# A change to a kernel

A Trainium2 kernel in Tile. Each change is traced through the code before it is run; then its result is given, and at the end why.

## The inputs

From the reference program:

~~~python
D_MODEL = 2048
BATCH = 1
SEQ = 256
DEPTH = 1
MLA_HEADS = 16
MLA_Q_RANK = 512
MLA_KV_RANK = 256
MLA_NOPE_DIM = 128
MLA_ROPE_DIM = 64
MLA_V_DIM = 128
ROPE_THETA = 10000.0
SWA_Q_HEADS = 32
SWA_KV_HEADS = 4
SWA_HEAD_DIM = 64
SWA_GROUP = SWA_Q_HEADS // SWA_KV_HEADS
WINDOW = 128
BLOCK = 128
REL_BUCKETS = 32
REL_MAX_DIST = 128
D_FF = 5632
CONV_WIDTH = 3
N_BRANCHES = 2
EPS = 1e-6
MLA_WIDTH = MLA_HEADS * MLA_V_DIM
SWA_WIDTH = SWA_Q_HEADS * SWA_HEAD_DIM
SWA_KV_WIDTH = SWA_KV_HEADS * SWA_HEAD_DIM
IN_SPLITS = (MLA_Q_RANK, MLA_KV_RANK, MLA_ROPE_DIM, SWA_WIDTH, SWA_KV_WIDTH, SWA_KV_WIDTH, N_BRANCHES * D_MODEL)
IN_COLS = MLA_Q_RANK + MLA_KV_RANK + MLA_ROPE_DIM + SWA_WIDTH + 2 * SWA_KV_WIDTH + N_BRANCHES * D_MODEL
HEAD_DIM = 128
GRID_W = 64
Q_BLOCK = 128
A_Q_HEADS = 8
A_KV_HEADS = 2
A_GROUP = A_Q_HEADS // A_KV_HEADS
B_HEADS = 8
WIN_ROWS_MAX = 8
WIN_COLS = 16
A_WIDTH = A_Q_HEADS * HEAD_DIM
B_WIDTH = B_HEADS * HEAD_DIM
D_FF_2 = 4 * D_MODEL
def setup_inputs(seed=0):
    out = dict(first_inputs(seed))
    for name, value in second_inputs(seed + 1).items():
        if name != "x":
            out[name + "_2"] = value
    return out
def setup_inputs(seed=0):
    import zlib
    import numpy as np
    out = dict(_drawn_inputs(seed))
    spreads = {}
    factors = {'ffn_conv_b': 8.0,
     'q_norm_2': 8.0,
     'k_norm_2': 8.0,
     'pre_ple_norm_2': 7.006,
     'post_ple_norm_2': 2.73,
     'rel_pos_bias_2': 6.293}
    for name, (base, spread) in spreads.items():
        noise = np.random.default_rng([zlib.crc32(name.encode()), seed]).standard_normal(out[name].shape)
        drawn = base * np.exp(spread * noise) if base else spread * noise
        out[name] = __import__('jax').numpy.asarray(drawn.astype(out[name].dtype))
    for name, factor in factors.items():
        out[name] = (out[name] * factor).astype(out[name].dtype)
    return out
~~~

## The kernel

This version passes the check below. Parts that the changes do not touch are left out, as marked.

~~~python
import math
from contextlib import ExitStack
import numpy as np
import concourse.bass as bass
import concourse.tile as tile
from concourse import mybir
from concourse._compat import with_exitstack
F32 = mybir.dt.float32
F32R = mybir.dt.float32r
I32 = mybir.dt.int32
AF = mybir.ActivationFunctionType
ALU = mybir.AluOpType
AX = mybir.AxisListType
P = 128
T = 256
D = 2048
NEG = -1.0e30
EPS = 1e-6
MANUAL = {mybir.EngineType.Activation, mybir.EngineType.DVE}
GRID_W = 64
def _wst(w):
    k, n = w.shape
    kt, nt = k // P, n // P
    a = w.reshape(kt, P, nt, P).transpose(2, 1, 0, 3)
    if kt >= 8:
        return a.reshape(nt, P, kt // 8, 8 * P).transpose(0, 2, 1, 3).reshape(-1, P, 8 * P)
    g = 8 // kt
    return a.reshape(nt // g, g, P, kt * P).transpose(0, 2, 1, 3).reshape(-1, P, 8 * P)
def _act(w, nw, kp):
    k, n = w.shape
    a = w.reshape(k // P // kp, kp, P, n // nw, nw).transpose(3, 0, 2, 1, 4)
    return a.reshape(-1, P, kp * nw)
_SWA_PERM = [h for i in range(8) for h in (i, 8 + i)] + [h for i in range(8) for h in (16 + i, 24 + i)]
def _layout(inp):
    f = {k: np.asarray(v) for k, v in inp.items()}
    o = {}
    o["x"] = f["x"][0]
    o["xT"] = f["x"][0].reshape(T, 16, P).transpose(2, 1, 0)
    for k in ("norm_mix_post", "norm_ffn_post", "mla_q_norm", "mla_kv_norm", "q_norm_2", "k_norm_2",
              "post_mix_norm_2", "post_mlp_norm_2", "post_ple_norm_2"):
# ... lines 41 to 45 left out
    w = f["w_in"][0]
    o["w_cq"] = _act(w[:, 0:512], 512, 2)
    o["w_ckv"] = _act(w[:, 512:832], 320, 2)
    qs = w[:, 832:2880].reshape(D, 32, 64)[:, _SWA_PERM].reshape(D, D)
    o["w_qs"] = _wst(qs)
# ... lines 51 to 92 left out
    o["c_t5m"] = np.tile(np.where(valid, 0.0, NEG).astype(np.float32), (32, 1))
# ... lines 94 to 101 left out
    C = np.concatenate([np.cos(row), np.cos(row), np.cos(col), np.cos(col)], 1)
    S = np.concatenate([-np.sin(row), np.sin(row), -np.sin(col), np.sin(col)], 1)
# ... lines 104 to 108 left out
    o["c_win"] = np.tile(win, (1, 4))
    return {k: np.ascontiguousarray(v) for k, v in o.items()}
@with_exitstack
def two_blocks(ctx: ExitStack, tc: tile.TileContext, a, out):
    nc = tc.nc
    big = ctx.enter_context(tc.tile_pool(name="big", bufs=1))
    wp = ctx.enter_context(tc.tile_pool(name="wp", bufs=3))
    cst = ctx.enter_context(tc.tile_pool(name="cst", bufs=1))
    wk = ctx.enter_context(tc.tile_pool(name="wk", bufs=2))
    sm = ctx.enter_context(tc.tile_pool(name="sm", bufs=4))
    pmm = ctx.enter_context(tc.tile_pool(name="pmm", bufs=4, space=bass.MemoryType.PSUM))
    paux = ctx.enter_context(tc.tile_pool(name="paux", bufs=4, space=bass.MemoryType.PSUM))
    dr = ctx.enter_context(tc.tile_pool(name="dr", bufs=1, space=bass.MemoryType.DRAM))
    def tT(name, dt=F32R):
        return big.tile([P, 2, 16, T], dt, tag="T", name=name, bufs=3)
    def tA(name, shape=(P, 2, D)):
        return big.tile(list(shape), F32, tag="A", name=name, bufs=2)
    def tQ(name, shape=(P, D), dt=F32):
        return big.tile(list(shape), dt, tag="Q", name=name, bufs=2)
    def tS(name, shape, dt=F32):
        return big.tile(list(shape), dt, tag="S", name=name, bufs=2)
    def mm_ps(name):
        return pmm.tile([P, 512], F32, tag="mm", name=name)
    def aux_ps(name):
        return paux.tile([P, 512], F32, tag="aux", name=name)
    def small(n, name):
        return sm.tile([P, n], F32, tag=f"sm{n}", name=name)
    ident = cst.tile([P, P], F32, tag="ident", name="ident")
    nc.gpsimd.dma_start(out=ident, in_=a["c_ident"])
    def piece(ap, n, pool=False, into=None):
        st = wp.tile([P, n], F32, tag="wst", name="wst")
        nc.sync.dma_start(out=st, in_=ap)
        if into is None:
            hi = wp.tile([P, n], F32R, tag="whi", name="whi")
            lo = wp.tile([P, n], F32R, tag="wlo", name="wlo")
        else:
            hi, lo = into[:, 0, :n], into[:, 1, :n]
        nc.scalar.copy(hi, st)
        (nc.gpsimd if pool else nc.vector).tensor_tensor(out=lo, in0=st, in1=hi.bitcast(F32), op=ALU.subtract)
        return hi, lo
    def hold():
        t = tT("hold").rearrange("p a b q -> p (a b q)").rearrange("p (g s n) -> p g s n", g=4, s=2)
        return [t[:, g] for g in range(4)]
    def after(later, earlier):
        tc.add_manual_dep(later.ins, earlier.ins.name,
                          mybir.DependencyInfo(mybir.DependencyClass.NoSync, mybir.DependencyReason.DATA),
                          reason="issue order")
    def wst_head(name, kt, xT, evac):
        raw = {}
        def ev(pn, t, ps):
            raw[t] = wk.tile([P, 512], F32, tag="p", name="up0", bufs=3)
            nc.scalar.copy(raw[t], ps)
            if t == 1:
                for i in range(4):
                    tp = aux_ps("utp")
                    for u in range(2):
                        nc.tensor.transpose(tp[:, u * P:(u + 1) * P], raw[u][:, i * P:(i + 1) * P], ident)
                    evac(i, tp[:, :T])
        return act_head(name, 0, 512, kt, xT, ev)
    def act_head(name, pn, nw, kt, xT, evac):
        xh, xl = xT
        ps = [mm_ps(f"ps_{name}{pn}_{t}") for t in range(2)]
        w = {}
        def load(g, into=None):
            w[g] = piece(a[name][pn * (kt // 2) + g], 2 * nw, True, into)
        def mm(g, t):
            hi, lo = w[g]
            sl = slice(t * P, (t + 1) * P)
            for j in range(2):
                k = 2 * g + j
                wh, wl = hi[:, j * nw:(j + 1) * nw], lo[:, j * nw:(j + 1) * nw]
                sh, sx = xh[:, k, sl], xl[:, k, sl]
                nc.tensor.matmul(ps[t][:, :nw], lhsT=sh, rhs=wh, start=k == 0, stop=False)
                nc.tensor.matmul(ps[t][:, :nw], lhsT=sh, rhs=wl, start=False, stop=False)
                nc.tensor.matmul(ps[t][:, :nw], lhsT=sx, rhs=wh, start=False, stop=k == kt - 1)
        def done():
            for t in range(2):
                evac(pn, t, ps[t][:, :nw])
        return load, mm, done
    def act_tail(name, pn, nw, kp, kt, k0, k1, xT, koff, room, last, lag=3):
        xh, xl = xT
        ps = [mm_ps(f"ps_{name}{pn}_{t}") for t in range(2)]
        w = {}
        gs = list(range(k0 // kp, k1 // kp))
        seq = [(g, t) for g in gs[:-lag] for t in range(2)] + [(g, 0) for g in gs[-lag:]] + [None] + \
            [(g, 1) for g in gs[-lag:]]
        for q in seq:
            if q is None:
                yield 0, ps[0][:, :nw]
                continue
            g, t = q
            if t == 0:
                i = g - gs[-lag]
                w[g] = piece(a[name][pn * (kt // kp) + g], kp * nw, False, room[i] if i >= 0 else None)
            hi, lo = w[g]
            for j in range(kp):
                k = g * kp + j
                wh, wl = hi[:, j * nw:(j + 1) * nw], lo[:, j * nw:(j + 1) * nw]
                sh, sl = xh[:, k - koff, t * P:(t + 1) * P], xl[:, k - koff, t * P:(t + 1) * P]
                nc.tensor.matmul(ps[t][:, :nw], lhsT=sh, rhs=wh, start=k == k0, stop=False)
                nc.tensor.matmul(ps[t][:, :nw], lhsT=sh, rhs=wl, start=False, stop=False)
                m = nc.tensor.matmul(ps[t][:, :nw], lhsT=sl, rhs=wh, start=False, stop=k == k1 - 1)
        last.append(m)
        yield 1, ps[1][:, :nw]
    def wst_tiles(name, tiles, kt, xT, evac, base=0):
        xh, xl = xT
        if kt >= 8:
            for i in tiles:
                ps = mm_ps(f"ps_{name}{i}")
                for h in range(kt // 8):
                    hi, lo = piece(a[name][(i - base) * (kt // 8) + h], 8 * P)
                    for k in range(8):
                        kk = h * 8 + k
                        wh, wl = hi[:, k * P:(k + 1) * P], lo[:, k * P:(k + 1) * P]
                        nc.tensor.matmul(ps[:, :T], lhsT=wh, rhs=xh[:, kk], start=kk == 0, stop=False)
                        nc.tensor.matmul(ps[:, :T], lhsT=wh, rhs=xl[:, kk], start=False, stop=False)
                        nc.tensor.matmul(ps[:, :T], lhsT=wl, rhs=xh[:, kk], start=False, stop=kk == kt - 1)
                evac(i, ps[:, :T])
                yield
        else:
            g = 8 // kt
            for pc in range(len(tiles) // g):
                hi, lo = piece(a[name][pc], 8 * P)
                for j in range(g):
                    i = pc * g + j
                    ps = mm_ps(f"ps_{name}{i}")
                    for k in range(kt):
                        o = (j * kt + k) * P
                        wh, wl = hi[:, o:o + P], lo[:, o:o + P]
                        nc.tensor.matmul(ps[:, :T], lhsT=wh, rhs=xh[:, k], start=k == 0, stop=False)
                        nc.tensor.matmul(ps[:, :T], lhsT=wh, rhs=xl[:, k], start=False, stop=False)
                        nc.tensor.matmul(ps[:, :T], lhsT=wl, rhs=xh[:, k], start=False, stop=k == kt - 1)
                    evac(i, ps[:, :T])
                    yield
    def act_panels(name, panels, nw, kp, kt, k0, k1, xT, evac, koff=0):
        xh, xl = xT
        for pn in panels:
            ps = [mm_ps(f"ps_{name}{pn}_{t}") for t in range(2)]
            for g in range(k0 // kp, k1 // kp):
                hi, lo = piece(a[name][pn * (kt // kp) + g], kp * nw)
                jt = [(j, t) for j in range(kp) for t in range(2)]
                if (g + 1) * kp == k1:
                    jt.sort(key=lambda v: v[1])
                for j, t in jt:
                    k = g * kp + j
                    wh, wl = hi[:, j * nw:(j + 1) * nw], lo[:, j * nw:(j + 1) * nw]
                    if True:
                        sh, sl = xh[:, k - koff, t * P:(t + 1) * P], xl[:, k - koff, t * P:(t + 1) * P]
                        nc.tensor.matmul(ps[t][:, :nw], lhsT=sh, rhs=wh, start=k == k0, stop=False)
                        nc.tensor.matmul(ps[t][:, :nw], lhsT=sh, rhs=wl, start=False, stop=False)
                        nc.tensor.matmul(ps[t][:, :nw], lhsT=sl, rhs=wh, start=False, stop=k == k1 - 1)
            for t in range(2):
                evac(pn, t, ps[t][:, :nw])
            yield
    def act_first(panels, kt, xT):
        xh, xl = xT
        ps = [[mm_ps(f"ps_{name}{pn}_{t}") for t in range(2)] for name, pn, _, _ in panels]
        for g in range(kt // 2):
            for (name, pn, nw, _), pst in zip(panels, ps):
                hi, lo = piece(a[name][pn * (kt // 2) + g], 2 * nw, True)
                for j in range(2):
                    k = 2 * g + j
                    wh, wl = hi[:, j * nw:(j + 1) * nw], lo[:, j * nw:(j + 1) * nw]
                    for t in range(2):
                        sh, sl = xh[:, k, t * P:(t + 1) * P], xl[:, k, t * P:(t + 1) * P]
                        nc.tensor.matmul(pst[t][:, :nw], lhsT=sh, rhs=wh, start=k == 0, stop=False)
                        nc.tensor.matmul(pst[t][:, :nw], lhsT=sh, rhs=wl, start=False, stop=False)
                        nc.tensor.matmul(pst[t][:, :nw], lhsT=sl, rhs=wh, start=False, stop=k == kt - 1)
        for (_, pn, nw, evac), pst in zip(panels, ps):
            for t in range(2):
                evac(pn, t, pst[t][:, :nw])
    def run(gen):
        for _ in gen:
            pass
    def weave(main, filler, per):
        fl = iter(filler)
        acc = 0.0
        for _ in main:
            acc += per
            while acc >= 1:
                next(fl, None)
                acc -= 1
        for _ in fl:
            pass
    def rsqrt_steps(ss, n, cols, y):
        v = small(cols, "v")
        t = small(cols, "t")
        u = small(cols, "u")
        nc.vector.tensor_scalar(out=v, in0=ss, scalar1=1.0 / n, scalar2=EPS, op0=ALU.mult, op1=ALU.add)
        yield
        nc.vector.tensor_scalar(out=y.bitcast(I32), in0=v.bitcast(I32), scalar1=-0.5, scalar2=1597463007.0,
                                op0=ALU.mult, op1=ALU.add)
        nc.vector.tensor_scalar(out=u, in0=v, scalar1=-0.5, scalar2=None, op0=ALU.mult)
        yield
        for it in range(3):
            if cols <= 2:
                for c in range(cols):
                    s = slice(c, c + 1)
                    nc.vector.scalar_tensor_tensor(out=t[:, s], in0=y[:, s], scalar=y[:, s], in1=u[:, s],
                                                   op0=ALU.mult, op1=ALU.mult)
            else:
                nc.vector.tensor_tensor(out=t, in0=y, in1=y, op=ALU.mult)
                nc.vector.tensor_tensor(out=t, in0=t, in1=u, op=ALU.mult)
            yield
            nc.vector.scalar_tensor_tensor(out=y, in0=t, scalar=1.5, in1=y, op0=ALU.add, op1=ALU.mult)
            yield
    def rsqrt(ss, n, cols, out=None):
        y = small(cols, "y") if out is None else out
        run(rsqrt_steps(ss, n, cols, y))
        return y
    def gain(name, n=D):
        g = tQ(f"g_{name}", (P, n))
        nc.gpsimd.dma_start(out=g, in_=a[name].partition_broadcast(P))
        return g
    def split_to(hi, lo, src):
        nc.scalar.copy(hi, src)
        nc.vector.tensor_tensor(out=lo, in0=src, in1=hi.bitcast(F32), op=ALU.subtract)
    def transpose_split(src, n, hiT, loT, t):
        for g in range(0, n, 4):
            m = min(4, n - g)
            tp = aux_ps("tp")
            for j in range(m):
                nc.tensor.transpose(tp[:, j * P:(j + 1) * P], src[:, (g + j) * P:(g + j + 1) * P], ident)
            v = tp[:, :m * P].rearrange("p (j q) -> p j q", j=m)
            split_to(hiT[:, g:g + m, t * P:(t + 1) * P], loT[:, g:g + m, t * P:(t + 1) * P], v)
    def scaled_split(hT, k, src, g):
        nc.scalar.activation(hT[:, 0, k], src, AF.Copy, scale=g)
        nc.vector.scalar_tensor_tensor(out=hT[:, 1, k], in0=src, scalar=g, in1=hT[:, 0, k].bitcast(F32),
                                       op0=ALU.mult, op1=ALU.subtract)
    def row_squares(x, ss, t, cs=range(4)):
        for c in cs:
            junk = wk.tile([P, 512], F32, tag="p", name="junk", bufs=3)
            last = nc.scalar.activation(junk, x[:, t, c * 512:(c + 1) * 512], AF.Square,
                                        accum_out=ss[:, t, c:c + 1])
        return last
    def row_stats(ss, bc=True):
        s2 = small(2, "s2")
        nc.vector.tensor_reduce(out=s2, in_=ss, axis=AX.X, op=ALU.add)
        r = cst.tile([P, 2], F32, tag="r", name="r", bufs=2)
        rsqrt(s2, D, 2, out=r)
        if not bc:
            return r, None
        rp = aux_ps("rp")
        for t in range(2):
            nc.tensor.matmul(rp[:, t * P:(t + 1) * P], lhsT=r[:, t:t + 1].to_broadcast([P, P]), rhs=ident,
                             start=True, stop=True)
        R = tQ("R", (P, T))
        nc.vector.tensor_copy(R, rp[:, :T])
        return r, R
    class Residual:
        def __init__(self, x, y, ss, gi=None, hT=None):
            self.x, self.y, self.ss, self.gi, self.hT, self.r, self.tp = x, y, ss, gi, hT, {}, {}
        def norm(self, t):
            s1 = small(1, "s1")
            nc.vector.tensor_reduce(out=s1, in_=self.ss[:, t], axis=AX.X, op=ALU.add)
            yield
            self.r[t] = cst.tile([P, 1], F32, tag="rt", name="rt", bufs=4)
            yield from rsqrt_steps(s1, D, 1, self.r[t])
        def add(self, t, c):
            sl = slice(c * 256, (c + 1) * 256)
            nc.vector.scalar_tensor_tensor(out=self.x[:, t, sl], in0=self.y[:, t, sl], scalar=self.r[t],
                                           in1=self.x[:, t, sl], op0=ALU.mult, op1=ALU.add)
        def turn(self, t, c):
            tp = aux_ps("tp")
            for k in range(2):
                m = nc.tensor.transpose(tp[:, k * P:(k + 1) * P],
                                        self.x[:, t, (2 * c + k) * P:(2 * c + k + 1) * P], ident)
            h = self.hT[:, :, 2 * c:2 * c + 2, t * P:(t + 1) * P]
            for k in range(2):
                nc.scalar.activation(h[:, 0, k], tp[:, k * P:(k + 1) * P], AF.Copy,
                                     scale=gpre[:, self.gi, 2 * c + k:2 * c + k + 1])
            self.tp[t, c] = tp
            return m
        def rest(self, t, c):
            tp = self.tp.pop((t, c))
            h = self.hT[:, :, 2 * c:2 * c + 2, t * P:(t + 1) * P]
            for k in range(2):
                nc.vector.scalar_tensor_tensor(out=h[:, 1, k], in0=tp[:, k * P:(k + 1) * P],
                                               scalar=gpre[:, self.gi, 2 * c + k:2 * c + k + 1],
                                               in1=h[:, 0, k].bitcast(F32), op0=ALU.mult, op1=ALU.subtract)
    edr = dr.tile([4, 2, P, 512], F32, name="edr")
    last_act = []
    def embed(pn, room):
        pst = tS("pst", (P, 2, T))
        nc.gpsimd.dma_start(out=pst, in_=a["pT"])
        psp = tS("psp", (P, 2, 2, T), F32R)
        m = nc.scalar.copy(psp[:, 0], pst)
        if last_act:
            after(m, last_act[0])
        nc.vector.tensor_tensor(out=psp[:, 1], in0=pst, in1=psp[:, 0].bitcast(F32), op=ALU.subtract)
        hi, lo = piece(a["w_pp"][pn], 1024, True, room)
        ps = [mm_ps(f"ps_pp{pn}_{t}") for t in range(2)]
        def mm(prev):
            for t in range(2):
                for k in range(2):
                    wh, wl = hi[:, k * 512:(k + 1) * 512], lo[:, k * 512:(k + 1) * 512]
                    sh, sl = psp[:, 0, k, t * P:(t + 1) * P], psp[:, 1, k, t * P:(t + 1) * P]
                    m = nc.tensor.matmul(ps[t], lhsT=sh, rhs=wh, start=k == 0, stop=False)
                    if k == 0:
                        after(m, prev[t])
                    nc.tensor.matmul(ps[t], lhsT=sh, rhs=wl, start=False, stop=False)
                    nc.tensor.matmul(ps[t], lhsT=sl, rhs=wh, start=False, stop=k == 1)
        def done():
            for t in range(2):
                e = wk.tile([P, 512], F32, tag="pT", name="pe")
                nc.scalar.copy(e, ps[t])
                nc.gpsimd.dma_start(out=edr[pn, t], in_=e)
        return mm, done
    def boundary(tail, ev, pn_e, res, head, x, bc=True):
        name, pn, nw, kp, kt, k0, k1, xT, koff = tail
        add, turn, rest = res.add, res.turn, res.rest
        room = hold()
        emm, edone = embed(pn_e, room[3])
        last = []
        it = act_tail(name, pn, nw, kp, kt, k0, k1, xT, koff, room, last)
        t, ps = next(it)
        load, mm, done = head()
        with tc.manual_schedule(engines=MANUAL):
# ... lines 427 to 431 left out
            add(0, 1)
            t, ps = next(it)
            ev(pn, t, ps)
            turn(0, 0)
# ... lines 436 to 438 left out
            def bulk():
                add(0, 2)
                turn(0, 2)
                yield
                rest(0, 0)
                load(3, room2[0])
                yield
                for c in range(3, 6):
                    add(0, c)
                    turn(0, c)
                    yield
                    rest(0, c - 2)
                    yield
            room2 = hold()
            weave(res.norm(1), bulk(), 1.0)
            ss = cst.tile([P, 2, 4], F32, tag="ss", name="ssx", bufs=2)
            sq = iter([(0, 0), (0, 1), (1, 0), (0, 2), (1, 1), (0, 3)])
            plan = """m00 a10 r04 l4 m10 a11 r05 m20 r10 a06 m01 l5 m30 r11 a12 m11 m40 r06 a07 l6 r12 m21
                      m50 e a13 r07 l7 m60 a14 r13 m31 s s m70 a15 r14 m41 s s a16 r15 m51 s a17 r16 m61 s
                      r17 m71"""
            for op in plan.split():
                if op[0] == "m":
                    mm(int(op[1]), int(op[2]))
                elif op[0] == "a":
                    add(int(op[1]), int(op[2]))
                    turn(int(op[1]), int(op[2]))
                elif op[0] == "r":
                    rest(int(op[1]), int(op[2]))
                elif op[0] == "l":
                    g = int(op[1])
                    load(g, room2[g - 3] if g < 7 else None)
                elif op[0] == "e":
                    edone()
                else:
                    t, c = next(sq)
                    row_squares(x, ss, t, [c])
            last_act[:] = [row_squares(x, ss, 1, [2, 3])]
        r, R = row_stats(ss, bc)
        return r, R, done
    def stats(tag):
        return cst.tile([P, 2, 4], F32, tag="ss", name=f"ss{tag}", bufs=2)
    gpre = cst.tile([P, 5, 16], F32, tag="gpre", name="gpre")
    nc.scalar.dma_start(out=gpre, in_=a["g_pre"])
    xT = tA("xT", (P, 16, T))
    x = tA("x")
    hT = tT("hT")
    hp = (hT[:, 0], hT[:, 1])
    for c in range(8):
        nc.scalar.dma_start(out=xT[:, 2 * c:2 * c + 2], in_=a["xT"][:, 2 * c:2 * c + 2])
        for k in (2 * c, 2 * c + 1):
            scaled_split(hT, k, xT[:, k], gpre[:, 0, k:k + 1])
    for t in range(2):
        nc.gpsimd.dma_start(out=x[:, t], in_=a["x"][t * P:(t + 1) * P, :])
    ss1 = stats("x")
    for t in range(2):
        row_squares(x, ss1, t)
    r1, R1 = row_stats(ss1)
    causal = cst.tile([P, T], F32, tag="mask", name="causal")
    nc.gpsimd.dma_start(out=causal, in_=a["c_causal"])
    rk = cst.tile([P, 2, T], F32, tag="tab", name="rk")
    rope = rk[:, 0].rearrange("p (t c d) -> p t c d", t=2, c=2)
    krT = rk[:, 1]
    nc.gpsimd.dma_start(out=rope, in_=a["c_rope"])
    relt = wk.tile([32, 32], F32, tag="p", name="relt", bufs=3)
    nc.gpsimd.dma_start(out=relt, in_=a["rel_table"])
    t5 = wk.tile([32, 384], F32, tag="p", name="t5", bufs=3)
    nc.gpsimd.dma_start(out=t5, in_=a["c_t5"])
    t5m = wk.tile([32, 384], F32, tag="pT", name="t5m")
    nc.gpsimd.dma_start(out=t5m, in_=a["c_t5m"])
    bps = aux_ps("bps")
    nc.tensor.matmul(bps[:32, :384], lhsT=relt, rhs=t5, start=True, stop=True)
    bsb = wk.tile([32, 384], F32, tag="bias", name="bsb")
    nc.vector.tensor_tensor(out=bsb, in0=bps[:32, :384], in1=t5m, op=ALU.add)
    bdr = dr.tile([32, 384], F32, name="bdr")
    nc.gpsimd.dma_start(out=bdr, in_=bsb)
    sink = cst.tile([P, 32], F32, tag="sink", name="sink")
    nc.gpsimd.dma_start(out=sink, in_=a["swa_sinks"].partition_broadcast(P))
    nsink = cst.tile([P, 32], F32, tag="nsink", name="nsink")
    nc.vector.tensor_scalar(out=nsink, in0=sink, scalar1=-1.0, scalar2=None, op0=ALU.mult)
    cqT = tQ("cqT", (P, 2, 4, T), F32R)
    ckvT = tS("ckvT", (P, 2, 2, T), F32R)
    def latent_norm(ps, n, gt, dst, t):
        junk = wk.tile([P, 512], F32, tag="p", name="junk", bufs=3)
        ss = small(1, "s1")
        nc.scalar.activation(junk[:, :n], ps, AF.Square, scale=r1[:, t:t + 1], accum_out=ss)
        r = rsqrt(ss, n, 1)
        nc.vector.tensor_tensor(out=r, in0=r, in1=r1[:, t:t + 1], op=ALU.mult)
        cn = wk.tile([P, 512], F32, tag="pT", name="cn")
        nc.vector.scalar_tensor_tensor(out=cn[:, :n], in0=ps, scalar=r, in1=gt, op0=ALU.mult, op1=ALU.mult)
        transpose_split(cn, n // P, dst[:, 0], dst[:, 1], t)
    gq = wk.tile([P, 512], F32, tag="bias", name="gq")
    nc.gpsimd.dma_start(out=gq, in_=a["mla_q_norm"].partition_broadcast(P))
    gkv = wk.tile([P, 256], F32, tag="bias", name="gkv")
    nc.gpsimd.dma_start(out=gkv, in_=a["mla_kv_norm"].partition_broadcast(P))
    def ev_cq(pn, t, ps):
        latent_norm(ps, 512, gq, cqT, t)
    def ev_ckv(pn, t, ps):
        latent_norm(ps[:, :256], 256, gkv, ckvT, t)
        kr = wk.tile([P, 64], F32, tag="bias", name="kr")
        nc.scalar.activation(kr, ps[:, 256:320], AF.Copy, scale=r1[:, t:t + 1])
        t1 = wk.tile([P, 2, 64], F32, tag="p", name="kr1", bufs=3)
        t2 = wk.tile([P, 2, 64], F32, tag="pT", name="kr2")
        nc.vector.tensor_tensor(out=t1[:, 0], in0=kr, in1=rope[:, t, 0], op=ALU.mult)
        nc.vector.tensor_tensor(out=t2[:, 0, :32], in0=kr[:, 32:], in1=rope[:, t, 1, :32], op=ALU.mult)
        nc.vector.tensor_tensor(out=t2[:, 0, 32:], in0=kr[:, :32], in1=rope[:, t, 1, 32:], op=ALU.mult)
        nc.vector.tensor_tensor(out=t1[:, 0], in0=t1[:, 0], in1=t2[:, 0], op=ALU.add)
        nc.vector.tensor_copy(t1[:, 1], t1[:, 0])
        tp = aux_ps("krtp")
        nc.tensor.transpose(tp[:, :P], t1.rearrange("p a b -> p (a b)"), ident)
        nc.vector.tensor_copy(krT[:, t * P:(t + 1) * P], tp[:, :P])
    act_first([("w_cq", 0, 512, ev_cq), ("w_ckv", 0, 320, ev_ckv)], 16, hp)
    def rev(v):
        return v.rearrange("p (b q) -> p b q", b=2)[:, :, ::-1]
    def fwd(v):
        return v.rearrange("p (b q) -> p b q", b=2)
    qs = tA("qs", (P, 16, T))
    kvs = tS("kvs", (P, 2, 2, T))
    def ev_ks(i, ps):
        nc.vector.tensor_tensor(out=kvs[:, 0, i], in0=ps, in1=R1, op=ALU.mult)
    def ev_vs(pn, t, ps):
        nc.scalar.activation(kvs[:, 1, t], ps, AF.Copy, scale=r1[:, t:t + 1])
    def ev_qs(i, ps):
        nc.vector.scalar_tensor_tensor(out=rev(qs[:, i]), in0=fwd(ps), scalar=0.125, in1=fwd(R1),
                                       op0=ALU.mult, op1=ALU.mult)
    run(wst_tiles("w_ks", range(2), 16, hp, ev_ks))
    run(act_panels("w_vs", [0], 256, 4, 16, 0, 16, hp, ev_vs))
    run(wst_tiles("w_qs", range(16), 16, hp, ev_qs))
    gT = tT("gT", F32).rearrange("p a b q -> p (a b) q")
    def ev_gate(i, ps):
        nc.vector.tensor_tensor(out=gT[:, i], in0=ps, in1=R1, op=ALU.mult)
    def swa():
        st = {}
        def scores(i):
            bt = wk.tile([P, 2, T], F32, tag="bias", name="bt")
            for e in range(2):
                src = bdr[2 * i + e:2 * i + e + 1, :]
                nc.gpsimd.dma_start(out=bt[:, e], in_=bass.AP(tensor=src.tensor, offset=src.offset,
                                                             ap=[[1, P], [1, T]]))
            kt = i // 8
            nm = small(4, "nm")
            den = small(4, "den")
            pp = []
            for e in range(2):
                po = e * 64
                sc = aux_ps("sc")
                nc.tensor.matmul(sc[:, 0:128], lhsT=qs[po:po + 64, i, 0:128], rhs=kvs[po:po + 64, 0, kt, 0:128],
                                 start=True, stop=True)
                nc.tensor.matmul(sc[:, 128:384], lhsT=qs[po:po + 64, i, 128:256], rhs=kvs[po:po + 64, 0, kt, :],
                                 start=True, stop=True)
                p = wk.tile([P, 512], F32, tag="p", name="p", bufs=3)
                h = 2 * i + e
# ... lines 590 to 595 left out
                for b, (c0, c1) in enumerate(((0, 128), (128, 384))):
                    nc.scalar.activation(p[:, c0:c1], p[:, c0:c1], AF.Exp, scale=-1.0,
                                         bias=nm[:, 2 * e + b:2 * e + b + 1],
                                         accum_out=den[:, 2 * e + b:2 * e + b + 1])
                pp.append(p)
            es = small(4, "es")
            for e in range(2):
                h = 2 * i + e
                nc.scalar.activation(es[:, 2 * e:2 * e + 2], nm[:, 2 * e:2 * e + 2], AF.Exp, bias=sink[:, h:h + 1])
            nc.vector.tensor_tensor(out=den, in0=den, in1=es, op=ALU.add)
            nc.vector.reciprocal(den, den)
# ... lines 607 to 611 left out
        def pv(i):
            pp = st.pop(i)
            po_ = aux_ps("pv")
            for e in range(2):
# ... lines 616 to 618 left out
                pT = wk.tile([P, 512], F32, tag="pT", name="pT")
                if e == 0:
                    nc.vector.tensor_copy(pT[:, :384], tp[:, :384])
                else:
                    nc.scalar.copy(pT[:, :384], tp[:, :384])
                kvh = 2 * (i // 8) + e
                oo = po_[e * 64:(e + 1) * 64]
                nc.tensor.matmul(oo[:, 0:256], lhsT=kvs[:, 1, 0, kvh * 64:(kvh + 1) * 64], rhs=pT[:, 0:256],
                                 start=True, stop=False)
                nc.tensor.matmul(oo[:, 128:256], lhsT=kvs[:, 1, 1, kvh * 64:(kvh + 1) * 64], rhs=pT[:, 256:384],
                                 start=False, stop=True)
            nc.scalar.copy(fwd(qs[:, i]), rev(po_[:, :T]))
        for i in range(16 + 1):
            if i < 16:
                scores(i)
            yield
            if i >= 1:
                pv(i - 1)
            yield
    weave(swa(), wst_tiles("w_gate", range(32), 16, hp, ev_gate), 1.0)
    osT = tT("osT")
    for i in range(16):
# ... lines 641 to 647 left out
    def ev_qn(i, ps):
        nc.scalar.copy(qn[:, i], ps)
    def ev_kn(i, ps):
        nc.vector.tensor_copy(kn[:, i], ps)
    def ev_va(pn, t, ps):
        nc.scalar.copy(va[:, t, pn * 512:(pn + 1) * 512], ps)
    def ev_qr(pn, t, ps):
        t1 = wk.tile([P, 8, 64], F32, tag="p", name="qr1", bufs=3)
        t2 = wk.tile([P, 8, 64], F32, tag="pT", name="qr2")
# ... lines 657 to 666 left out
        for j in range(4):
            nc.tensor.transpose(tp[:, j * P:(j + 1) * P], tf[:, j * P:(j + 1) * P], ident)
        nc.scalar.copy(qr[:, pn * 4:pn * 4 + 4, t * P:(t + 1) * P], tp.rearrange("p (j q) -> p j q", j=4))
    run(act_panels("w_qr", range(2), 512, 2, 4, 0, 4, cqp, ev_qr))
    run(wst_tiles("w_qn", range(16), 4, cqp, ev_qn))
# ... lines 672 to 676 left out
    def mla():
        st = {}
        def scores(h):
            po = (h % 2) * 64
            sc = aux_ps("sc")
            for c0, c1, q0, kn_ in ((0, 128, 0, 128), (128, 384, 128, 256)):
                nc.tensor.matmul(sc[:, c0:c1], lhsT=qn[:, h, q0:q0 + 128], rhs=kn[:, h, :kn_],
                                 start=True, stop=False)
                nc.tensor.matmul(sc[:, c0:c1], lhsT=qr[po:po + 64, h // 2, q0:q0 + 128], rhs=krT[po:po + 64, :kn_],
                                 start=False, stop=True)
            p = wk.tile([P, 512], F32, tag="p", name="p", bufs=3)
            nm = small(2, "nm2")
            den = small(2, "den2")
            for b, (c0, c1, m0) in enumerate(((0, 128, 128), (128, 384, 0))):
                nc.vector.tensor_tensor_reduce(out=p[:, c0:c1], in0=sc[:, c0:c1], in1=causal[:, m0:], scale=-msc,
                                               scalar=1.0e30, op0=ALU.add, op1=ALU.min, accum_out=nm[:, b:b + 1])
                nc.scalar.activation(p[:, c0:c1], p[:, c0:c1], AF.Exp, scale=-1.0, bias=nm[:, b:b + 1],
                                     accum_out=den[:, b:b + 1])
            nc.vector.reciprocal(den, den)
# ... lines 696 to 699 left out
        def pv(h):
            p = st.pop(h)
            tp = aux_ps("ptp")
            for j in range(3):
                nc.tensor.transpose(tp[:, j * P:(j + 1) * P], p[:, j * P:(j + 1) * P], ident)
            pT = wk.tile([P, 512], F32, tag="pT", name="pT")
            nc.scalar.copy(pT[:, :384], tp[:, :384])
            po = aux_ps("pv")
            nc.tensor.matmul(po[:, 0:256], lhsT=va[:, 0, h * P:(h + 1) * P], rhs=pT[:, 0:256], start=True, stop=False)
            nc.tensor.matmul(po[:, 128:256], lhsT=va[:, 1, h * P:(h + 1) * P], rhs=pT[:, 256:384],
                             start=False, stop=True)
            nc.vector.tensor_copy(qn[:, h], po[:, :T])
        for h in range(17):
            if h < 16:
                scores(h)
            if h >= 1:
                pv(h - 1)
            yield
    def ev_swa(i, ps):
        nc.vector.tensor_tensor(out=gT[:, 16 + i], in0=ps, in1=gT[:, 16 + i], op=ALU.mult)
# ... lines 720 to 724 left out
    def ev_mla(i, ps):
        m = wk.tile([P, T], F32, tag="p", name="m", bufs=3)
        nc.vector.tensor_tensor(out=m, in0=ps, in1=gT[:, i], op=ALU.mult)
        nc.gpsimd.tensor_tensor(out=m, in0=m, in1=gT[:, 16 + i], op=ALU.add)
        split_to(mT[:, 0, i], mT[:, 1, i], m)
# ... lines 730 to 733 left out
    y = tA("y")
    ss = stats("a")
    def make_ev(y, ss, g, acc, last):
        def ev(pn, t, ps):
            sl = slice(pn * 512, (pn + 1) * 512)
            if not last:
                if acc:
                    nc.vector.tensor_tensor(out=y[:, t, sl], in0=ps, in1=y[:, t, sl], op=ALU.add)
                else:
                    nc.scalar.copy(y[:, t, sl], ps)
                return
            junk = wk.tile([P, 512], F32, tag="p", name="junk", bufs=3)
            if acc:
                nc.vector.tensor_tensor(out=y[:, t, sl], in0=ps, in1=y[:, t, sl], op=ALU.add)
                nc.scalar.activation(junk, y[:, t, sl], AF.Square, accum_out=ss[:, t, pn:pn + 1])
                nc.gpsimd.tensor_tensor(out=y[:, t, sl], in0=y[:, t, sl], in1=g[:, sl], op=ALU.mult)
            else:
                nc.scalar.activation(junk, ps, AF.Square, accum_out=ss[:, t, pn:pn + 1])
                nc.vector.tensor_tensor(out=y[:, t, sl], in0=ps, in1=g[:, sl], op=ALU.mult)
        return ev
    g = gain("norm_mix_post")
    ev = make_ev(y, ss, g, False, True)
    mp = (mT[:, 0], mT[:, 1])
    run(act_panels("w_out", range(3), 512, 2, 16, 0, 16, mp, ev))
    hT = tT("hT2")
    hp = (hT[:, 0], hT[:, 1])
    up_ev = {}
    r2, R2, up_done = boundary(("w_out", 3, 512, 2, 16, 0, 16, mp, 0), ev, 0, Residual(x, y, ss, 1, hT),
                               lambda: wst_head("w_up_f", 16, hp, lambda i, ps: up_ev[0](i, ps)), x)
    cw = cst.tile([P, 3, 44], F32, tag="cw", name="cw")
    nc.gpsimd.dma_start(out=cw, in_=a["conv_w"])
    cb = cst.tile([P, 44], F32, tag="cb", name="cb")
    nc.gpsimd.dma_start(out=cb, in_=a["conv_b"])
    y = tA("yf")
    ss = stats("b")
    g = gain("norm_ffn_post")
    def ffn_up(blk, gt, base):
        hold = {}
        def ev(i, ps):
            j = i // 2
            if i % 2 == 0:
                av = wk.tile([P, T], F32, tag="pT", name="av")
                nc.vector.tensor_tensor(out=av, in0=ps, in1=R2, op=ALU.mult)
                c = wk.tile([P, T], F32, tag="p", name="c", bufs=3)
                nc.scalar.activation(c, av, AF.Identity, bias=cb[:, j:j + 1], scale=cw[:, 2, j:j + 1])
                nc.vector.scalar_tensor_tensor(out=c[:, 1:], in0=av[:, :T - 1], scalar=cw[:, 1, j:j + 1],
                                               in1=c[:, 1:], op0=ALU.mult, op1=ALU.add)
# ... lines 781 to 784 left out
                hold[j] = c
            else:
                c = hold.pop(j)
                nc.vector.tensor_tensor(out=c, in0=ps, in1=c, op=ALU.mult)
                split_to(gt[:, 0, j - base], gt[:, 1, j - base], c)
        lo = 2 * blk[0]
        if lo == 0:
            up_ev[0] = ev
            up_done()
            lo = 4
        run(wst_tiles("w_up", range(lo, 2 * blk[1]), 16, hp, ev, base=4))
    def down(name, kt, blk, gt, y, ss, g, first, last):
        ev = make_ev(y, ss, g, not first, last)
        gp = (gt[:, 0], gt[:, 1])
        run(act_panels(name, range(3 if last else 4), 512, 2, kt, blk[0], blk[1], gp, ev, koff=blk[0]))
        return (name, 3, 512, 2, kt, blk[0], blk[1], gp, blk[0]), ev
    def blocked_ffn(blocks, up, dn_name, kt, y, ss, g):
        gts = {}
        for b, blk in enumerate(blocks):
            gts[b] = tT("gb")
            up(blk, gts[b], blk[0])
            if b >= 1:
                down(dn_name, kt, blocks[b - 1], gts.pop(b - 1), y, ss, g, b == 1, False)
        b = len(blocks) - 1
        return down(dn_name, kt, blocks[b], gts.pop(b), y, ss, g, False, True)
    tail, ev = blocked_ffn([(0, 16), (16, 32), (32, 44)], ffn_up, "w_down", 44, y, ss, g)
    hT = tT("hT3")
    hp = (hT[:, 0], hT[:, 1])
# ... lines 813 to 815 left out
    win = cst.tile([P, T], F32, tag="mask", name="win")
    nc.gpsimd.dma_start(out=win, in_=a["c_win"])
    axial = cst.tile([P, 2, 2, P], F32, tag="tab", name="axial")
# ... lines 819 to 827 left out
    ssq = cst.tile([P, 2, 10], F32, tag="ssq", name="ssq")
    def ev_qkva(pn, t, ps):
# ... lines 830 to 834 left out
        junk = wk.tile([P, 512], F32, tag="p", name="junk", bufs=3)
# ... lines 836 to 843 left out
    def rope_a(t):
# ... lines 845 to 849 left out
        for h0, nh in ((0, 4), (4, 4), (8, 2)):
            v = rv[:, h0:h0 + nh]
            t1 = wk.tile([P, 4, P], F32, tag="p", name="ra1", bufs=3)
            t2 = wk.tile([P, 4, P], F32, tag="pT", name="ra2")
# ... lines 854 to 869 left out
    def ev_qkb(i, ps):
        if i < 8:
            nc.vector.scalar_tensor_tensor(out=rev(qb[:, i]), in0=fwd(ps), scalar=hsc, in1=fwd(R3),
                                           op0=ALU.mult, op1=ALU.mult)
        else:
            nc.vector.tensor_tensor(out=kb[:, i - 8], in0=ps, in1=R3, op=ALU.mult)
    def ev_vb(pn, t, ps):
        nc.scalar.activation(vb[:, t, pn * 512:(pn + 1) * 512], ps, AF.Copy, scale=r3[:, t:t + 1])
    oT = tT("oT")
    def attend(h, q, k, v, bias, dst):
# ... lines 880 to 882 left out
        p = wk.tile([P, 2, T], F32, tag="p", name="p", bufs=3)
# ... lines 884 to 902 left out
        for kt in range(2):
            for b in range(2):
                nc.tensor.transpose(tp[:, (kt * 2 + b) * P:(kt * 2 + b + 1) * P], p[:, b, kt * P:(kt + 1) * P], ident)
        pT = wk.tile([P, 2, T], F32, tag="pT", name="pT")
        nc.scalar.copy(pT.rearrange("p a q -> p (a q)"), tp)
        po = aux_ps("pv")
        for kt in range(2):
# ... lines 910 to 915 left out
    def pipeline(gens):
        prev = None
        for gn in gens:
            next(gn)
            if prev is not None:
                next(prev)
            prev = gn
            yield
        next(prev)
        yield
    def att_a():
        return pipeline(attend(h, qka[:, h], qka[:, 8 + h // 4], lambda t, h=h: vaa[:, t, (h // 4) * P:(h // 4 + 1) * P],
                               None, h) for h in range(8))
    def win_bias(h):
        bt = wk.tile([P, 2, T], F32, tag="bias", name="wb")
        W = 127
        for b in range(2):
            for r in range(2):
                src = bass.AP(tensor=a["rpb"].tensor, offset=h * 15 * W + (6 - 2 * b + r) * W,
                              ap=[[1, 64], [W, 4], [1, 64]])
                nc.gpsimd.dma_start(out=bt[r * 64:(r + 1) * 64, b].rearrange("p (a c) -> p a c", a=4), in_=src)
            nc.gpsimd.tensor_tensor(out=bt[:, b], in0=bt[:, b], in1=win, op=ALU.add)
        return bt
    def att_b():
        return pipeline(attend(h, qb[:, h], kb[:, h], lambda t, h=h: vb[:, t, h * P:(h + 1) * P],
                               win_bias(h), 8 + h) for h in range(8))
# ... lines 942 to 950 left out
    hT = tT("hT4")
    hp = (hT[:, 0], hT[:, 1])
# ... lines 953 to 958 left out
    def mlp_up(blk, gt, base):
        def ev(i, ps):
            r = wk.tile([P, T], F32, tag="p", name="r", bufs=3)
            nc.vector.scalar_tensor_tensor(out=r, in0=ps, scalar=0.0, in1=R4, op0=ALU.max, op1=ALU.mult)
            nc.vector.tensor_tensor(out=r, in0=r, in1=r, op=ALU.mult)
            split_to(gt[:, 0, i - base], gt[:, 1, i - base], r)
        lo = blk[0]
        if lo == 0:
            up_ev[0] = ev
            up_done()
            lo = 4
        run(wst_tiles("w_up_2", range(lo, blk[1]), 16, hp, ev, base=4))
    tail, ev = blocked_ffn([(0, 16), (16, 32), (32, 48), (48, 64)], mlp_up, "w_down_2", 64, y, ss, g)
    hT = tT("hT5")
    hp = (hT[:, 0], hT[:, 1])
    pg_ev = {}
    r5, _, pg_done = boundary(tail, ev, 3, Residual(x, y, ss, 4, hT),
                              lambda: act_head("w_pg", 0, 512, 16, hp, lambda *v: pg_ev[0](*v)), x, False)
    e = tT("e", F32).rearrange("p a b q -> p (a b q)")[:, :2 * D].rearrange("p (t d) -> p t d", t=2)
    for pn in range(4):
# ... lines 979 to 982 left out
    def ev_pg(pn, t, ps):
        sl = slice(pn * 512, (pn + 1) * 512)
        s = wk.tile([P, 512], F32, tag="p", name="s", bufs=3)
        nc.scalar.activation(s, ps, AF.Sigmoid, scale=r5[:, t:t + 1])
        nc.vector.tensor_tensor(out=e[:, t, sl], in0=e[:, t, sl], in1=s, op=ALU.mult)
        nc.scalar.activation(s, e[:, t, sl], AF.Square, accum_out=ss[:, t, pn:pn + 1])
        nc.gpsimd.tensor_tensor(out=e[:, t, sl], in0=e[:, t, sl], in1=g[:, sl], op=ALU.mult)
# ... lines 990 to 993 left out
    for t, ps in act_tail("w_pg", 3, 512, 2, 16, 0, 16, hp, 0, hold(), []):
# ... lines 995 to 1001 left out
def kernel(**inputs):
# ... lines 1003 to 1007 left out
    for name, v in data.items():
        arrays[f"in_{name}_dram"] = v
        aps[name] = nc.dram_tensor(f"in_{name}_dram", v.shape, mybir.dt.from_np(v.dtype), kind="ExternalInput").ap()
    out = nc.dram_tensor("out_0_dram", (T, D), F32, kind="ExternalOutput").ap()
# ... lines 1012 to 1016 left out
~~~

## The check

Each version is built for the chip and then run in the instruction-level simulator with its race detector on. The run must end, and the outputs must be finite and agree with the reference within bounds. A version can fail by a data race, a semaphore race, a deadlock, NaN or inf, wrong values, a read of memory that it has not written, or a refusal by the build. The simulator fills memory that was never written with NaN and refuses most reads of bytes that still belong to an earlier tile. Tile gives a tile its slot at its first write; tiles of one tag take their slots in the order in which the code first writes them, while other ready work may be reordered; a deadlock over slots is found when the kernel is built.

## Change 1, to the kernel above

~~~diff
--- before.py
+++ after.py
@@ -260,23 +260,6 @@
             for t in range(2):
                 evac(pn, t, ps[t][:, :nw])
             yield
-    def act_first(panels, kt, xT):
-        xh, xl = xT
-        ps = [[mm_ps(f"ps_{name}{pn}_{t}") for t in range(2)] for name, pn, _, _ in panels]
-        for g in range(kt // 2):
-            for (name, pn, nw, _), pst in zip(panels, ps):
-                hi, lo = piece(a[name][pn * (kt // 2) + g], 2 * nw, True)
-                for j in range(2):
-                    k = 2 * g + j
-                    wh, wl = hi[:, j * nw:(j + 1) * nw], lo[:, j * nw:(j + 1) * nw]
-                    for t in range(2):
-                        sh, sl = xh[:, k, t * P:(t + 1) * P], xl[:, k, t * P:(t + 1) * P]
-                        nc.tensor.matmul(pst[t][:, :nw], lhsT=sh, rhs=wh, start=k == 0, stop=False)
-                        nc.tensor.matmul(pst[t][:, :nw], lhsT=sh, rhs=wl, start=False, stop=False)
-                        nc.tensor.matmul(pst[t][:, :nw], lhsT=sl, rhs=wh, start=False, stop=k == kt - 1)
-        for (_, pn, nw, evac), pst in zip(panels, ps):
-            for t in range(2):
-                evac(pn, t, pst[t][:, :nw])
     def run(gen):
         for _ in gen:
             pass
@@ -477,22 +460,45 @@
         return r, R, done
     def stats(tag):
         return cst.tile([P, 2, 4], F32, tag="ss", name=f"ss{tag}", bufs=2)
+    first = small(1, "first")
+    nc.vector.memset(first, 0.0)
+    nc.scalar.copy(first, first)
     gpre = cst.tile([P, 5, 16], F32, tag="gpre", name="gpre")
     nc.scalar.dma_start(out=gpre, in_=a["g_pre"])
     xT = tA("xT", (P, 16, T))
     x = tA("x")
     hT = tT("hT")
     hp = (hT[:, 0], hT[:, 1])
-    for c in range(8):
-        nc.scalar.dma_start(out=xT[:, 2 * c:2 * c + 2], in_=a["xT"][:, 2 * c:2 * c + 2])
-        for k in (2 * c, 2 * c + 1):
+    ss1 = stats("x")
+    def load_x(k0, k1):
+        nc.sync.dma_start(out=xT[:, k0:k1], in_=a["xT"][:, k0:k1])
+        for k in range(k0, k1):
             scaled_split(hT, k, xT[:, k], gpre[:, 0, k:k + 1])
-    for t in range(2):
-        nc.gpsimd.dma_start(out=x[:, t], in_=a["x"][t * P:(t + 1) * P, :])
-    ss1 = stats("x")
-    for t in range(2):
-        row_squares(x, ss1, t)
-    r1, R1 = row_stats(ss1)
+    def start(panels, order):
+        ps = [[mm_ps(f"ps_{name}_{t}") for t in range(2)] for name, _ in panels]
+        have = 0
+        for i, g in order:
+            name, nw = panels[i]
+            fine = g == 0
+            w = []
+            for j in range(2):
+                k = 2 * g + j
+                if k >= have:
+                    load_x(k, k + (1 if fine else 2))
+                    have = k + (1 if fine else 2)
+                if fine:
+                    w.append(piece(a[name][g][:, j * nw:(j + 1) * nw], nw))
+                elif j == 0:
+                    hi, lo = piece(a[name][g], 2 * nw)
+                    w = [(hi[:, u * nw:(u + 1) * nw], lo[:, u * nw:(u + 1) * nw]) for u in range(2)]
+                wh, wl = w[j]
+                for t in range(2):
+                    sh, sl = hT[:, 0, k, t * P:(t + 1) * P], hT[:, 1, k, t * P:(t + 1) * P]
+                    nc.tensor.matmul(ps[i][t][:, :nw], lhsT=sh, rhs=wh, start=k == 0, stop=False)
+                    nc.tensor.matmul(ps[i][t][:, :nw], lhsT=sh, rhs=wl, start=False, stop=False)
+                    nc.tensor.matmul(ps[i][t][:, :nw], lhsT=sl, rhs=wh, start=False, stop=k == 15)
+            yield
+        return [[v[:, :nw] for v in q] for q, (_, nw) in zip(ps, panels)]
     causal = cst.tile([P, T], F32, tag="mask", name="causal")
     nc.gpsimd.dma_start(out=causal, in_=a["c_causal"])
     rk = cst.tile([P, 2, T], F32, tag="tab", name="rk")
@@ -546,7 +552,25 @@
         tp = aux_ps("krtp")
         nc.tensor.transpose(tp[:, :P], t1.rearrange("p a b -> p (a b)"), ident)
         nc.vector.tensor_copy(krT[:, t * P:(t + 1) * P], tp[:, :P])
-    act_first([("w_cq", 0, 512, ev_cq), ("w_ckv", 0, 320, ev_ckv)], 16, hp)
+    order = [(i, g) for g in range(6) for i in range(2)] + [(1, 6), (1, 7), (0, 6), (0, 7)]
+    steps = start([("w_cq", 512), ("w_ckv", 320)], order)
+    r1 = R1 = None
+    try:
+        for n in range(20):
+            next(steps)
+            if n in (5, 7):
+                t = (n - 5) // 2
+                nc.sync.dma_start(out=x[:, t], in_=a["x"][t * P:(t + 1) * P, :])
+            if n in (8, 10):
+                row_squares(x, ss1, (n - 8) // 2)
+            if n == 11:
+                r1, R1 = row_stats(ss1)
+    except StopIteration as end:
+        ps_cq, ps_ckv = end.value
+    for t in range(2):
+        ev_ckv(0, t, ps_ckv[t])
+    for t in range(2):
+        ev_cq(0, t, ps_cq[t])
     def rev(v):
         return v.rearrange("p (b q) -> p b q", b=2)[:, :, ::-1]
     def fwd(v):
~~~

### Trace

1. The hunks in order.
- Hunk 1 removes `act_first`: four `mm` PSUM tiles, `piece(..., True)` calls, and evacuation in the order cq, ckv.
- Hunk 2 adds `first` (tag `sm1`, [128,1]) with a VectorE memset and a ScalarE copy in place. It moves `ss1` up, removes the `xT` loop, the `x` loads, `row_squares` and `row_stats`, and adds `load_x` (sync queue) and the generator `start` (tags `mm`, `wst`, `whi`, `wlo`).
- Hunk 3 drives `start` over `order`, places the `x` loads, `row_squares` and `row_stats` at given `n`, then evacuates ckv before cq. It touches, among others, tags `A`, `ss`, `r`, `Q`, `bias`, `p`, `pT`, `aux`, `S`.

2. `first`. `nc.vector.memset(first, 0.0)` writes it before `nc.scalar.copy(first, first)` reads it. Both operands are fp32 SBUF, legal on both engines, and Tile supplies the semaphore. The tile is released after the copy, leaving all four `sm1` slots for `latent_norm` (`s1`, `y`, `v`, `t`, `u`).
That is five tiles on four slots. In `latent_norm` and `rsqrt_steps` the first writes are `ss`, `v`, `y`, `u`, then `t`; `ss` has its last read in the line that writes `v`, so `t` takes that slot.

3. `load_x` by hand. `order` has 12 + 4 = 16 entries.
- n=0, (0,0), fine: k=0 loads 0:1, have=1; k=1 loads 1:2, have=2.
- n=1, (1,0): k=0,1 are below have; no load.
- n=2, (0,1): k=2 loads 2:4, have=4; k=3 needs nothing.
- n=10, (0,5): loads 10:12.
- n=12, (1,6): loads 12:14. n=13, (1,7): loads 14:16. n=14 and 15 load nothing.
Each `hT[:, :, k]` is written by `scaled_split` before the first matmul that reads it, and all 16 are written once.

4. Weight slices. `_act(w, nw, 2)` yields [8, 128, 2·nw] with one panel, so `a[name][g]` equals the old `pn * (kt // 2) + g` at pn=0. The fine slice `[:, j * nw:(j + 1) * nw]` is k-tile j of group 0: rows of 2048 B or 1280 B, contiguous. `w[j]` exists after the `append` in the fine case; otherwise j=0 builds both halves. With `pool=False` the subtraction goes to VectorE, two SBUF inputs both starting at partition 0. The smaller pieces fit the slots sized to 1024 columns, and each piece is released by the matmuls printed right after it.

5. PSUM accumulation. `ps[i][t]` are four `mm` tiles on four slots, one bank each. Panel 0 runs g = 0..5, 6, 7 and panel 1 the same, so `start=k == 0` is each tile's first matmul and `stop=k == 15` its last. No other `mm_ps` tile is written before the evacuation lines; `bps` and `rp` are `aux`.

6. The driver. Yields come at n=0..15; `next` at n=16 raises `StopIteration` carrying the return value, within `range(20)`. n=5 loads `x[:,0]`, n=7 `x[:,1]`; n=8 and n=10 square t=0 and t=1 into all four columns of `ss1`; n=11 reduces. `r1` and `R1` are bound before `ev_ckv` is called. Tag `A`: `xT` and `x` hold the two slots, neither waiting on the other. Tag `Q`: `R` at n=11, then `cqT` in `ev_cq`, two tiles on two slots.

7. Tags `p` and `pT` after moving `row_squares` below `relt` and `t5`. Three `p` slots: `relt`, `t5`, then the first `junk`. `relt` and `t5` are released by the `bps` matmul, which needs only their two DMAs. `t5m` leaves `pT` at the add into `bsb`, the first `bias` tile. These close without a cycle.

8. Tag `bias`, `bufs=2` from pool `wk`. The first writes up to the evacuations, in code order:
- `bsb`, released by `dma_start(out=bdr, in_=bsb)`;
- `gq`, written by DMA, read only in `latent_norm(ps, 512, gq, cqT, t)`, for t=0 and t=1;
- `gkv`, taking the slot of `bsb`, read in `latent_norm(ps[:, :256], 256, gkv, ckvT, t)` for t=0 and t=1;
- `kr` for t=0, then `kr` for t=1.
In the old order both `ev_cq` calls came first and freed `gq`, so `kr`(0) took that slot while `gkv` stayed. In the new order `kr`(0) is written in `ev_ckv(0, 0, ...)` while `gq` and `gkv` hold both slots. Can either be released without `kr`(0) being written?

9. Release of `gkv`. Its last read is the `scalar_tensor_tensor` into `cn` in `ev_ckv` t=1. Other ready work may be reordered, so here only data dependencies, tag order and slots bind. Ahead of that read stand `junk` (tag `p`), the `sm1` tiles and `cn` (tag `pT`).
Order of first writes in `p`: `junk`(ckv0), `kr1`(0), `junk`(ckv1), `kr1`(1), `junk`(cq0), `junk`(cq1).
`kr1`(0) is first written by `tensor_tensor(out=t1[:, 0], in0=kr, in1=rope[:, t, 0])`, which reads `kr`(0). `junk`(ckv1) follows it in the tag, and the activation that writes it also produces `ss`, from which `r` and then `cn` follow. The chain: `kr`(0) needs a `bias` slot; `gkv` frees one after `cn`(ckv1); `cn`(ckv1) needs `r`, hence `junk`(ckv1); `junk`(ckv1) comes after `kr1`(0); `kr1`(0) needs `kr`(0). The chain returns to its start.
Tag `pT` gives the same loop: `cn`(ckv0), `kr2`(0), `cn`(ckv1), with `kr2`(0) written from `kr[:, 32:]`.

10. Release of `gq`. Its last read writes `cn`(cq1). In `pT` that tile comes after `kr2`(0), `cn`(ckv1), `kr2`(1) and `cn`(cq0); in `p`, `junk`(cq0) comes after `kr1`(0). Both routes pass through `kr`(0), so this slot stays held too.

11. Could `gq` or `gkv` get its slot late? `gq` is written before `gkv`, and `gkv` before `kr`(0), by tag order. `gq` cannot be released early (step 10), so once `gkv` is written both slots are taken on every schedule. A larger `bufs` does not apply: every printed `tag="bias"` tile uses the pool's 2. No part left out lies between `gq` and the evacuations.

12. Remaining places. Removed with `act_first` are only Tile's derived waits, which are generated anew from the accesses in `start`. The `x` loads move from GpSimd to the sync queue as plain fp32 copies with no cast, legal for HWDGE according to the Trainium skill's "DMA: Bandwidth & Descriptors". No tag grows, so no space sum is needed. The sums per accumulator keep their k order, so values would be unchanged.

13. Weighing. Steps 2 to 7 and 12 find indices, accumulation flags and first reads sound. Steps 8 to 11 find a slot cycle on `bias`: `gq` and `gkv` hold both slots, `kr`(0) waits for one, and both releases lie behind `kr`(0) through the write order of tags `p` and `pT`. It holds on every schedule and is found at build time, before any simulated access. The doubt is limited to how strictly the tag order binds. The forecast is a deadlock.

Verdict before the run: it deadlocks (chance of passing: 7 in 100).

### Result

The version deadlocked.

~~~text
DeadlockException: Deadlock detected!
Tile win_16415 (needed by I-16416, InstDMACopy from kernel.py::841) is waiting for a slot of tag 'mask' of pool 'cst' (bufs=1); all of that tag's slots are held by causal_90.
Tile axial_16417 (needed by I-16418, InstDMACopy from kernel.py::843) is waiting for a slot of tag 'tab' of pool 'cst' (bufs=1); all of that tag's slots are held by rk_92.
Tile ps_w_ks0_628 (needed by I-635, InstMatmult from kernel.py::223) is waiting for a slot of tag 'mm' of pool 'pmm' (bufs=4); all of that tag's slots are held by ps_w_ckv_0_118, ps_w_ckv_1_119, ps_w_cq_0_116, ps_w_cq_1_117.
Tile kr_526 (needed by I-527, InstActivation from kernel.py::544) is waiting for a slot of tag 'bias' of pool 'wk' (bufs=2); all of that tag's slots are held by gkv_114, gq_112.
Tile whi_723 (needed by I-725, InstTensorCopy from kernel.py::146) is waiting for a slot of tag 'whi' (without tag= or offset=, a tile's tag is its name) of pool 'wp' (bufs=3); all of that tag's slots are held by whi_631, whi_661, whi_693.
Tile wst_814 (needed by I-815, InstDMACopy from kernel.py::140) is waiting for a slot of tag 'wst' (without tag= or offset=, a tile's tag is its name) of pool 'wp' (bufs=3); all of that tag's slots are held by wst_721, wst_754, wst_784.
If the tiles on a line above must be live at the same time, raise bufs= for their tag or give some of them another tag.
  line 1036, in kernel: with tile.TileContext(nc, schedule_with_timeline_sim=True) as tc:
~~~

## Trying a fix

Steps 8 to 10 found this fault: kr_526 at line 544 waits on tag 'bias' (bufs=2), whose slots gkv_114 and gq_112 hold. The 'mm', 'whi', 'wst', 'mask' and 'tab' lines follow from it. Writing gq after both ev_ckv calls frees a slot.

~~~diff
--- before.py
+++ after.py
@@ -533,6 +533,4 @@
         nc.vector.scalar_tensor_tensor(out=cn[:, :n], in0=ps, scalar=r, in1=gt, op0=ALU.mult, op1=ALU.mult)
         transpose_split(cn, n // P, dst[:, 0], dst[:, 1], t)
-    gq = wk.tile([P, 512], F32, tag="bias", name="gq")
-    nc.gpsimd.dma_start(out=gq, in_=a["mla_q_norm"].partition_broadcast(P))
     gkv = wk.tile([P, 256], F32, tag="bias", name="gkv")
     nc.gpsimd.dma_start(out=gkv, in_=a["mla_kv_norm"].partition_broadcast(P))
@@ -570,4 +568,6 @@
     for t in range(2):
         ev_ckv(0, t, ps_ckv[t])
+    gq = wk.tile([P, 512], F32, tag="bias", name="gq")
+    nc.gpsimd.dma_start(out=gq, in_=a["mla_q_norm"].partition_broadcast(P))
     for t in range(2):
         ev_cq(0, t, ps_cq[t])
~~~

The order in 'bias' becomes bsb, gkv, kr(0), kr(1), gq. kr(0) takes the slot of bsb; gkv and kr(0) are released without gq, so kr(1) and gq follow. Both ev_ckv calls still precede ev_cq, which finds gq bound when called. No tag grows and no space is added. The remaining risk is a second fault, such as a race over the reordered loads, that the build never reached; it weighs little. Chance of passing: 88 in 100.

The patched version passed the check.

The run confirms that the new order of first writes in `bias` builds and that the check passes; the patched version was not run on a chip. The patch cures the fault and keeps the ckv-first evacuation. It gives up the early load of `gq`, which now waits for a slot that the ckv evacuation frees. A third `bias` slot would also break this cycle if there were space for it; it was not tried.

## Why change 1 failed

By Tile's slot rule, a slot is taken at the first write, and tiles of one tag are first written in code order. Where the release of every slot of a tag lies behind the tile that waits for one, even through another tag's order, no slot therefore comes free. Before the change, `act_first` evacuated cq first, so `gq` had its last read before `kr` was written. The cycle lies in the kernel's own slot demands.

On a chip. The build stops while the instructions are being ordered, so no program exists and nothing reaches a chip.

The trace in hindsight. The trace's forecast was right. Steps 8 to 10 decided the case and hold, and step 11 rightly ruled out a late slot for `gq`. The doubt in step 13 about how strictly tag order binds is settled for this build: the deadlock occurred, and reordering the first writes in `bias` removed it. Step 12's remark that values would be unchanged could not be run for the failing version; the patched version passed, so the check found no second fault behind the first. No deciding step rested on left-out lines.

To carry over. When a change reorders evacuation callbacks, list the first writes of each shared tag in the new order against its `bufs`. For each tile that waits for a slot, check that at least one holder's last use does not lie behind that tile, including through the write order of another tag. One holder is enough: in the patched version `gkv` is still released only behind `kr`(0), but `kr`(0) gets the slot of `bsb`.
